# A change to a kernel

A Trainium2 kernel in raw Bass. Each change is traced through the code before it is run; then its result is given, and at the end why.

## The inputs

From the reference program:

~~~python
D_MODEL = 1024
BATCH = 1
SEQ = 512
DEPTH = 1
DEC_BATCH = 1
DEC_SEQ = 32
PAST_LEN = 128
CHUNK = 64
Q_BLOCK = 128
H_A = 8
DH_A = 64
WA = H_A * DH_A
H_B = 8
DK_B = 64
DV_B = 128
QK_B = H_B * DK_B
V_B = H_B * DV_B
CONV_W = 4
CONV_DIM = 2 * QK_B + V_B
N_GROUPS = 4
EXPERTS_PER_GROUP = 8
N_EXPERTS = N_GROUPS * EXPERTS_PER_GROUP
TOP_K = 2
D_EXPERT = 512
MOE_BLOCK = 128
EPS = 1e-6
IN_SPLITS = (WA, WA, WA, H_A, QK_B, QK_B, V_B, H_B, H_B, V_B, D_MODEL, D_MODEL)
D_IN = 3 * WA + H_A + 2 * QK_B + V_B + 2 * H_B + V_B + 2 * D_MODEL
kernel_name = "fox_gdn_hier_moe_streaming_step"
_drawn_inputs = setup_inputs
def setup_inputs(seed: int = 0) -> dict:
    key = jax.random.key(seed)
    ks = jax.random.split(key, 32)
    f32 = jnp.float32
    L = DEPTH
    def nrm(k, shape, scale):
        return jax.random.normal(k, shape, f32) * scale
    def gain(k, shape):
        return 1.0 + 0.05 * jax.random.normal(k, shape, f32)
    dt = jnp.exp(jax.random.uniform(ks[13], (L, H_B), f32, math.log(0.001), math.log(0.1)))
    return {
        "x_prompt": nrm(ks[0], (BATCH, SEQ, D_MODEL), 1.0),
        "x_sample": nrm(ks[1], (DEC_BATCH, DEC_SEQ, D_MODEL), 1.0),
        "cache_fox_k": nrm(ks[2], (L, DEC_BATCH, PAST_LEN, H_A, DH_A), 1.0),
        "cache_fox_v": nrm(ks[3], (L, DEC_BATCH, PAST_LEN, H_A, DH_A), 1.0),
        "cache_fox_logf": jax.nn.log_sigmoid(1.0 + jax.random.normal(ks[4], (L, DEC_BATCH, PAST_LEN, H_A), f32)),
        "state_gdn": nrm(ks[5], (L, DEC_BATCH, H_B, DK_B, DV_B), 0.1),
        "state_gdn_conv": nrm(ks[6], (L, DEC_BATCH, CONV_W - 1, CONV_DIM), 1.0),
        "g_mix": gain(ks[7], (L, D_MODEL)),
        "w_in": nrm(ks[8], (L, D_MODEL, D_IN), D_MODEL ** -0.5),
        "b_f": 1.0 + 0.1 * jax.random.normal(ks[9], (L, H_A), f32),
        "g_qnorm": gain(ks[10], (L, DH_A)),
        "g_knorm": gain(ks[11], (L, DH_A)),
        "w_conv": nrm(ks[12], (L, CONV_W, CONV_DIM), CONV_W ** -0.5),
        "a_log": jnp.log(jax.random.uniform(ks[14], (L, H_B), f32, 1.0, 16.0)),
        "dt_bias": dt + jnp.log(-jnp.expm1(-dt)),
        "g_onorm": gain(ks[15], (L, DV_B)),
        "b_gate": nrm(ks[16], (L, 2 * D_MODEL), 0.1),
        "w_br_a": nrm(ks[17], (L, WA, D_MODEL), WA ** -0.5),
        "w_br_b": nrm(ks[18], (L, V_B, D_MODEL), V_B ** -0.5),
        "w_out": nrm(ks[19], (L, D_MODEL, D_MODEL), D_MODEL ** -0.5),
        "g_ffn": gain(ks[20], (L, D_MODEL)),
        "w_grp": nrm(ks[21], (L, D_MODEL, N_GROUPS), D_MODEL ** -0.5),
        "b_grp": nrm(ks[22], (L, N_GROUPS), 0.01),
        "w_exp": nrm(ks[23], (L, D_MODEL, N_EXPERTS), D_MODEL ** -0.5),
        "b_exp": nrm(ks[24], (L, N_EXPERTS), 0.01),
        "w_e1": nrm(ks[25], (L, N_EXPERTS, D_MODEL, D_EXPERT), D_MODEL ** -0.5),
        "w_e3": nrm(ks[26], (L, N_EXPERTS, D_MODEL, D_EXPERT), D_MODEL ** -0.5),
        "w_e2": nrm(ks[27], (L, N_EXPERTS, D_EXPERT, D_MODEL), D_EXPERT ** -0.5),
    }
def setup_inputs(seed=0):
    import zlib
    import numpy as np
    out = dict(_drawn_inputs(seed))
    spreads = {}
    factors = {'b_grp': 2.777, 'b_exp': 4.275}
    for name, (base, spread) in spreads.items():
        noise = np.random.default_rng([zlib.crc32(name.encode()), seed]).standard_normal(out[name].shape)
        drawn = base * np.exp(spread * noise) if base else spread * noise
        out[name] = __import__('jax').numpy.asarray(drawn.astype(out[name].dtype))
    for name, factor in factors.items():
        out[name] = (out[name] * factor).astype(out[name].dtype)
    return out
~~~

## The kernel

This version passes the check below. Parts that the changes do not touch are left out, as marked.

~~~python
from contextlib import ExitStack
import concourse.bass as bass
from concourse import mybir
DT = mybir.dt
F32, F32R, I32, U32 = DT.float32, DT.float32r, DT.int32, DT.uint32
ALU = mybir.AluOpType
ACT = mybir.ActivationFunctionType
AX = mybir.AxisListType
D = 1024
KD = D // 128
NS, NP = 32, 512
NT = NS + NP
# ... lines 13 to 41 left out
C_GB = C_GA + D
# ... lines 43 to 47 left out
class Marks:
    def __init__(self, sem, names):
        self.sem, self.at, self.made = sem, {n: i + 1 for i, n in enumerate(names)}, 0
    def mark(self, ins, name):
        self.made += 1
        assert self.at[name] == self.made, (name, self.at[name], self.made)
# ... lines 54 to 57 left out
    def __init__(self, eng, sem, start=0):
        self.eng, self.sem, self.n = eng, sem, start
# ... lines 60 to 95 left out
    def sem(self, name, ctx=None):
        s = self.nc.alloc_semaphore(name=name)
        if ctx is None:
            self.stage_sems.append(s)
        return s
# ... lines 101 to 114 left out
def build(nc, ins, outs):
    k = Kernel(nc, ins, outs)
    k.chains = {}
    with k.top:
        for which in ("vector", "scalar"):
# ... lines 120 to 124 left out
        k.table = nc.dram_tensor("token_rows", [NT, D], F32).ap()
        k.ytok = nc.dram_tensor("choice_rows", [4 * NT, D // 2], F32).ap()
# ... lines 127 to 132 left out
        rows = k.top.enter_context(ExitStack())
        with ExitStack() as mixer:
# ... lines 135 to 141 left out
            with ExitStack() as k.stream_ctx:
# ... lines 143 to 173 left out
                k.x = k.sb("x_rows", [128, 5, D], F32, rows)
# ... lines 175 to 178 left out
def start(k):
# ... lines 180 to 197 left out
    x = k.sb("x_in", [128, 5, D], F32, k.stage)
    k.junk = k.sb("nt_sq", [128, D], F32, k.stage)
    stat = k.sb("nt_stat", [128, 3, 5], F32, k.stage)
    xn = k.sb("nt_xn", [128, 2, D], F32, k.stage)
    g_mix = k.sb("g_mix_rows", [128, D], F32, k.stage)
    junk, rt, rr = k.junk, stat[:, 1], stat[:, 2]
# ... lines 204 to 206 left out
    gain, zeroed = k.sem("nt_gain"), k.sem("nt_zeroed")
    rms = k.sem("nt_rms")
    normed = k.sem("nt_normed")
    moved = k.sem("nt_moved")
    hi_done = k.sem("nt_hi")
    lo_done = k.sem("nt_lo")
    with nc.Block() as block:
        @block.vector
        def _(v):
# ... lines 216 to 231 left out
            def normalise(t):
                c0, n = TILES[t]
                v.wait_ge(rms, t + 1)
                c(nc.vector.reciprocal(rr[0:n, t:t + 1], rt[0:n, t:t + 1]))
                if t >= 2:
                    v.wait_ge(moved, t - 1)
                nc.vector.scalar_tensor_tensor(out=xn[0:n, t % 2, :], in0=x[0:n, t, :], scalar=rr[0:n, t:t + 1],
# ... lines 239 to 252 left out
        def _(g):
# ... lines 254 to 258 left out
            g.memset(k.first_stream.raw[:, 0], 0.0).then_inc(zeroed, 1)
# ... lines 260 to 278 left out
        def _(sp):
            for t, (c0, n) in enumerate(TILES):
                src = i["x_sample"][0] if t == 0 else i["x_prompt"][0, 128 * (t - 1):128 * t, :]
                sp.dma_start(x[0:n, t, :], src).then_inc(x_loaded[t], 16)
                if t == 0:
                    sp.dma_start(g_mix[:], i["g_mix"].broadcast_to([128, D])).then_inc(gain, 16)
            sp.wait_ge(zeroed, 1)
# ... lines 286 to 307 left out
        def _(a):
            c = k.chain(a, "scalar")
            a.wait_ge(early, 1)
            def squares(t):
                c0, n = TILES[t]
                a.wait_ge(x_loaded[t], 16)
                c(nc.scalar.activation(junk[0:n, :], x[0:n, t, :], ACT.Square, accum_out=stat[0:n, 0, t:t + 1]))
                nc.scalar.activation(rt[0:n, t:t + 1], stat[0:n, 0, t:t + 1], ACT.Sqrt, bias=k.eps[0:n, :],
                                     scale=1.0 / D).then_inc(rms, 1)
            def high(t):
                c0, n = TILES[t]
                a.wait_ge(moved, t + 1)
                for b in range(2):
                    nc.scalar.activation(k.xhi[:, 4 * b:4 * b + 4, c0:c0 + n],
                                         k.bank[4 + 2 * (t % 2) + b][:, 0:4 * n].rearrange("p (k n) -> p k n", k=4),
                                         ACT.Copy).then_inc(hi_done, 1)
# ... lines 324 to 334 left out
        def _(pe):
            pe.wait_ge(ints, 1)
            for t, (c0, n) in enumerate(TILES):
# ... lines 338 to 340 left out
                for d in range(KD):
                    last = nc.tensor.transpose(k.bank[4 + 2 * (t % 2) + d // 4][:, (d % 4) * n:(d % 4) * n + n],
                                               xn[0:n, t % 2, 128 * d:128 * d + 128], k.ident[0:n, 0:n])
                last.then_inc(moved, 1)
# ... lines 345 to 352 left out
    k.rows = {"x": (k.xhi, k.xlo)}
# ... lines 354 to 357 left out
class Stream:
# ... lines 359 to 374 left out
        before = sum(1 for j in range(c) if self.emptier[j] == self.emptier[c])
# ... lines 376 to 390 left out
    def split_hi(self, a, c):
# ... lines 392 to 395 left out
        self.k.nc.scalar.activation(self.whi[:, c % OPS, 0:nk, :], self.raw[:, c % RAWS, 0:nk, :], ACT.Copy)\
# ... lines 397 to 439 left out
def convolved_projections(k):
# ... lines 441 to 445 left out
    with ExitStack() as ctx:
# ... lines 447 to 455 left out
        logged, rows, turned, copied = (k.sem("sm_" + n) for n in ("logged", "rows", "turned", "copied"))
# ... lines 457 to 468 left out
        with nc.Block() as block:
# ... lines 470 to 492 left out
            def _(pe):
                for d in range(KD):
                    s.part(pe, 0, 1, d)
                for c in range(NCC):
                    s.product(pe, c + 1)
                    if c == 4:
# ... lines 499 to 502 left out
                        last.then_inc(turned, 1)
# ... lines 504 to 508 left out
            def _(a):
# ... lines 510 to 514 left out
                c_(nc.scalar.activation(k.sm_coef[64:72, :], k.sm_coef[64:72, :], ACT.Copy, scale=-1.0))
                c_(nc.scalar.activation(k.gq[:], k.gq[:], ACT.Copy, scale=DH ** -0.5))
                s.split_hi(a, LEAD)
                for c in range(NCC):
# ... lines 519 to 522 left out
                    nc.scalar.activation(cin[:, c % 2, 3:3 + NS], s.bank(c + 1, 0)[:, 0:NS], ACT.Copy)
                    nc.scalar.activation(cin[:, c % 2, 6 + NS:6 + HALF], s.bank(c + 1, 0)[:, NS:HALF], ACT.Copy)\
# ... lines 525 to 527 left out
                    nc.scalar.activation(cin[:, c % 2, 6 + HALF:6 + NT], s.bank(c + 1, 1)[:, 0:HALF], ACT.Copy)\
# ... lines 529 to 539 left out
            def _(v):
# ... lines 541 to 553 left out
                for c in range(NCC):
# ... lines 555 to 559 left out
                    if c == 5:
                        v.wait_ge(turned, 1)
# ... lines 562 to 581 left out
class Norms:
    def __init__(self, k, name, items, sq, rt, pairs):
        self.k, self.items, self.sq, self.rt, self.pairs = k, items, sq, rt, pairs
        self.nsq, self.nrt, self.npairs = sq.shape[1], rt.shape[1], len(pairs)
        self.squared, self.summed, self.logged, self.rooted, self.scaled = (
            k.sem(f"{name}_{n}") for n in ("squared", "summed", "logged", "rooted", "scaled"))
    def square(self, g, j):
        T, c = self.items[j][0:2]
# ... lines 590 to 592 left out
        self.k.nc.gpsimd.tensor_tensor(self.sq[:, j % self.nsq, :], T[:, c, :], T[:, c, :], ALU.mult).then_inc(self.squared, 1)
    def sums(self, pe, group):
        for j in group:
            pe.wait_ge(self.squared, j + 1)
# ... lines 597 to 628 left out
    def scale(self, v, group):
        for j in group:
            T, c, f = self.items[j][0:3]
            v.wait_ge(self.rooted, j + 1)
            self.k.nc.vector.scalar_tensor_tensor(out=T[:, c, :], in0=T[:, c, :], scalar=f, in1=self.rt[:, j % self.nrt, :],
                                                  op0=ALU.mult, op1=ALU.mult).then_inc(self.scaled, 1)
def delta_net(k):
# ... lines 636 to 642 left out
    rows = lambda a: slice(64 * a, 64 * a + 64)
# ... lines 644 to 652 left out
    with ExitStack() as ctx:
# ... lines 654 to 680 left out
        sem = lambda name: k.sem("g_" + name)
# ... lines 682 to 686 left out
        zeroed, unit, blocks_in, solved, flipped, back = (sem(n) for n in ("zeroed", "unit", "blocks_in", "solved", "flipped", "back"))
# ... lines 688 to 708 left out
        before, after = lambda t: S[:, (t + 1) % 2], lambda t: S[:, t % 2]
# ... lines 710 to 716 left out
        with nc.Block() as block:
            @block.sync
            def _(sp):
# ... lines 720 to 746 left out
                for r in range(1, 5):
                    for w, made, rows_out, gone in ((0, mt_m, k.mt_rows, mt_out), (1, at_m, k.at_rows, at_out)):
                        for a in A:
                            made.wait(sp, (r, a))
# ... lines 751 to 766 left out
                sp.wait_ge(zeroed, 2)
# ... lines 768 to 1132 left out
            def _(s):
                act = nc.scalar.activation
                def keep(name):
                    for c, h in fill.halves(name):
# ... lines 1137 to 1141 left out
                        act(dst, s_.bank(c, h)[:, 0:HALF], ACT.Copy if i < 4 else ACT.Silu).then_inc(s_.emptied_of(c), 1)
# ... lines 1143 to 1176 left out
                def keep_values(t, b):
                    w = width(t)
                    vT.wait(s, (t, b))
                    vgot.mark(act(vt[0:w, 512 * b:512 * b + 512], J[0:w, :], ACT.Copy), (t, b))
                def keep_inner(t):
                    w = width(t)
                    wsum.wait(s, t)
                    wgot.mark(act(inner(t)[:, :, 0:w], J[:, 0:4 * w].rearrange("p (u n) -> p u n", u=4), ACT.Copy, scale=-1.0), t)
                def keep_out(t):
                    w = width(t)
                    for a in A:
                        osum.wait(s, (t, a))
                        out.mark(act(k.yb[:, a::2, cols(t)], O[a][:, 0:4 * w].rearrange("p (u n) -> p u n", u=4), ACT.Copy),
# ... lines 1190 to 1216 left out
                for t in chunks:
                    low_m.wait(s, t)
                    lowa_c.mark(act(low[0:64], B[0][0:64, 0:256].rearrange("p (u n) -> p u n", u=8), ACT.Copy), t)
                    lowb_c.mark(act(low[64:128], B[1][64:128, 0:256].rearrange("p (u n) -> p u n", u=8), ACT.Copy), t)
# ... lines 1221 to 1223 left out
                    cross_c.mark(act(cross[64:128], B[4][64:128].rearrange("p (u n) -> p u n", u=8), ACT.Copy), t)
# ... lines 1225 to 1237 left out
            def _(g):
# ... lines 1239 to 1250 left out
                gp.memset(Xs[:], 0.0).then_inc(zeroed, 1)
                gp.memset(Xt[:], 0.0).then_inc(zeroed, 1)
# ... lines 1253 to 1333 left out
def head_rows(k):
# ... lines 1335 to 1352 left out
    with nc.Block() as block:
# ... lines 1354 to 1380 left out
        def _(pe):
# ... lines 1382 to 1384 left out
            def turn(t, bank, src, turned, copied):
# ... lines 1386 to 1390 left out
                last.then_inc(turned, 1)
# ... lines 1392 to 1467 left out
        def _(a):
# ... lines 1469 to 1474 left out
            def keep_values(t):
                n = TILES[t][1]
                a.wait_ge(tv, t + 1)
                nc.scalar.activation(vt[0:n, t, :], bv[t % 2][0:n, :], ACT.Copy).then_inc(vc, 1)
            def high(h):
                a.wait_ge(gate, h + 1)
                nc.scalar.activation(k.ybh[:, h, :], k.yb[:, h, :], ACT.Copy).then_inc(hi, 1)
            c = k.chain(a, "scalar")
            c(nc.scalar.activation(k.bgate[:], k.bgate[:], ACT.Copy, scale=0.5))
# ... lines 1484 to 1506 left out
def fox_heads(k):
# ... lines 1508 to 1524 left out
    masked, bias, biasc, score, biased, probs, scaled, turned, turnedc, out, outh, outl = (
        k.sem("f_" + n) for n in ("masked", "bias", "biasc", "score", "biased", "probs", "scaled", "turned", "turnedc",
                                  "out", "outh", "outl"))
    low_heads = k.sem("f_low_heads")
    S, T, O, Z = k.bank[2:4], k.bank[4:6], k.bank[6], k.bank[7]
    sides = [(a, f) for a in A for f in (slice(0, SK), slice(SK, NK))]
    with nc.Block() as block:
        @block.gpsimd
        def _(g):
            def mask(j):
# ... lines 1535 to 1537 left out
                if 0 < t < 4:
                    g.wait_ge(biased, j)
# ... lines 1540 to 1556 left out
        def _(pe):
# ... lines 1558 to 1568 left out
            def scores(j):
# ... lines 1570 to 1572 left out
                if j >= 1:
                    pe.wait_ge(biased, j)
# ... lines 1575 to 1579 left out
            def turn(j):
# ... lines 1581 to 1585 left out
                for a in A:
                    for i, (m0, mn) in enumerate(blocks):
                        last = nc.tensor.transpose(T[a][0:mn, i * n:i * n + n], pr[0:n, j % 2, a, m0:m0 + mn], k.ident[0:n, 0:n])
                last.then_inc(turned, 1)
# ... lines 1590 to 1616 left out
        def _(v):
# ... lines 1618 to 1628 left out
            def biases(j):
# ... lines 1630 to 1633 left out
                if j >= 2:
                    v.wait_ge(turned, j - 1)
# ... lines 1636 to 1641 left out
                nc.vector.tensor_scalar(st[0:n, 1, 2 * j:2 * j + 2], st[0:n, 0, 2 * j:2 * j + 2], -1.0, None, ALU.mult)\
                    .then_inc(biased, 1)
# ... lines 1644 to 1668 left out
        def _(a):
# ... lines 1670 to 1677 left out
            def spread(p, i):
                x, f = sides[i]
                a.wait_ge(bias, 4 * p + i + 1)
                if p >= 2 and i == 0:
                    a.wait_ge(biased, 5 * (p - 1))
                nc.scalar.activation(ncb[:, p % 2, x, f], Z[:, 0:f.stop - f.start], ACT.Copy).then_inc(biasc, 1)
            def exps(j):
                p, t = items[j]
                n, nk, blocks = sizes(t)
                a.wait_ge(biased, j + 1)
# ... lines 1688 to 1692 left out
            def copy(j):
                p, t = items[j]
                n, nk, blocks = sizes(t)
                a.wait_ge(turned, j + 1)
                if j >= 1:
                    a.wait_ge(out, j)
                for x in A:
                    if t == 0:
                        nc.scalar.activation(pT[:, x, 0:n], T[x][:, 0:n], ACT.Copy)
                        last = nc.scalar.activation(pT[0:NS, x, n:2 * n], T[x][0:NS, n:2 * n], ACT.Copy)
                    else:
                        last = nc.scalar.activation(pT[:, x, 0:nk], T[x][:, 0:nk], ACT.Copy)
                last.then_inc(turnedc, 1)
            def high(j):
# ... lines 1707 to 1709 left out
                nc.scalar.activation(k.yah[:, p, c0:c0 + n], O[:, 0:n], ACT.Copy).then_inc(outh, 1)
# ... lines 1711 to 1723 left out
def mixed_rows(k):
# ... lines 1725 to 1730 left out
    with nc.Block() as block:
# ... lines 1732 to 1758 left out
        def _(a):
            for c in range(KD):
# ... lines 1761 to 1771 left out
                nc.scalar.activation(mp[:, :, 0, c, :], prompt(c), ACT.Copy, scale=0.5)
                nc.scalar.activation(ms[:, 0, c, :], tmp[:, c % 2, 0:NS], ACT.Copy, scale=0.5).then_inc(high, 1)
# ... lines 1774 to 1795 left out
class OutStream:
# ... lines 1797 to 1812 left out
    def split_hi(self, a, j):
# ... lines 1814 to 1816 left out
        self.k.nc.scalar.activation(self.whi[:, j % KD, :], self.raw[:, j % KD, :], ACT.Copy).then_inc(self.hi, 1)
# ... lines 1818 to 1839 left out
ROW0 = [NP] + [128 * t for t in range(4)]
NL = 8 + NE
def expert_tensors(k):
    nc, ctx = k.nc, k.experts
    sem = lambda name: k.sem(name, ctx)
    k.w1, k.w3, k.w2 = [], [], []
    k.w1_loaded, k.w3_loaded, k.w2_loaded = ([sem(f"{w}_loaded{s}") for s in range(n)]
                                             for w, n in (("w1", RING + 1), ("w3", RING + 1), ("w2", RING)))
    for s in range(2):
        k.w1.append(k.sb(f"e_w1_{s}", [128, KD, FE], F32, k.rings))
        k.w3.append(k.sb(f"e_w3_{s}", [128, KD, FE], F32, k.rings))
        k.w2.append(k.sb(f"e_w2_{s}", [128, FE // 128, D], F32, k.rings))
    s, size = 2, 4 * KD * FE
    k.w1.append(k.over(f"e_w1_{s}", [128, KD, FE], F32, "late", 0))
    k.w3.append(k.over(f"e_w3_{s}", [128, KD, FE], F32, "late", size))
    k.w2.append(k.over(f"e_w2_{s}", [128, FE // 128, D], F32, "late", 2 * size))
    k.w1.append(k.over("e_w1_3", [128, KD, FE], F32, "late", 3 * size))
    k.w3.append(k.sb("e_w3_3", [128, KD, FE], F32, k.rings, high=True))
    k.halves = k.table.rearrange("t (two n) -> (t two) n", two=2)
    k.rest, k.begun, k.front = [sem(f"rest{i}") for i in range(3)], sem("b_begun"), [sem(f"front{i}") for i in range(2)]
    k.router_loaded, k.turned, k.copied = (sem(n) for n in ("router_loaded", "b_turned", "b_copied"))
    k.idx = k.sb("slot_token", [128, NB], I32, ctx)
    k.dst = k.sb("slot_target", [128, NB], I32, ctx)
    k.eid = k.sb("more_expert", [1, MORE], I32, ctx)
    k.nmore = k.sb("more_blocks", [1, 1], I32, ctx)
    k.wt = k.sb("token_weight", [128, 5, 2], F32, ctx)
    keep = lambda name, *dims: k.sb("c_" + name, [128] + list(dims), F32, ctx)
    k.lg, k.gm, k.em8, k.rank = keep("logits", 5, NL), keep("gmax", 5, 8), keep("emax", 5, 8), keep("rank", 2, 5)
    k.oh, k.iota, k.token, k.total = keep("oh", 2, 5, NE), keep("iota", NE), keep("token", 5), keep("total", NE)
    k.slots, k.half = keep("slots", 2 * SLOTS), keep("half", 2)
    k.last_tabled, k.cleared = sem("last_tabled"), sem("b_cleared")
    k.gain = k.sb("g_ffn_runs", [128, KD], F32, ctx)
    k.xn, k.xg = keep("xn", D), k.sb("b_rows", [128, RING, D // 2], F32, ctx)
    k.first_oh = k.over("c_first_oh", [128, 5, SLOTS], F32, "b_rows")
    k.sb("b_work", [128, D], F32, ctx)
    k.xT = k.over("b_xT", [128, KD, SLOTS], F32, "b_work")
    k.hm = k.over("b_hidden", [128, FE // 2], F32, "b_work", 4 * KD * SLOTS)
    k.hT = k.over("b_hiddenT", [128, 2, 128], F32, "b_work", 4 * KD * SLOTS + 2 * FE)
    k.xn_s = [k.over("c_xn_sample0", [128, D // 2], F32, "late", 16 * KD * FE),
              k.over("c_xn_sample1", [128, D // 2], F32, "b_work", 4 * KD * SLOTS)]
    k.joined = sem("b_joined")
    k.early = lambda name, *dims, dt=F32: k.within("c_" + name, [128] + list(dims), dt, "e_w3_3", size)
    k.wr, k.br, k.gcol = k.early("w_router", KD, NL), k.early("b_router", NL), k.early("g_ffn_cols", KD)
def load_router(k, sp):
    with k.nc.allow_non_contiguous_dma(reason="router columns"):
        for dst, src in ((k.wr[:, :, 0:GROUPS], k.i["w_grp"][0].rearrange("(k p) n -> p k n", p=128)),
                         (k.wr[:, :, 8:], k.i["w_exp"][0].rearrange("(k p) n -> p k n", p=128)),
                         (k.gcol[:], k.i["g_ffn"][0].rearrange("(k p) -> p k", p=128)),
                         (k.br[:, 0:GROUPS], k.i["b_grp"].broadcast_to([128, GROUPS])),
                         (k.br[:, 8:], k.i["b_exp"].broadcast_to([128, NE])),
                         (k.gain[:], k.i["g_ffn"][0].rearrange("(p k) -> p k", k=KD))):
            sp.dma_start(dst, src).then_inc(k.router_loaded, 16)
def expert_matrix(k, name, e):
    src = k.i[name]
    return src[0, e] if isinstance(e, int) else src[0, bass.ds(e, 1)].rearrange("o r n -> (o r) n")
def load_weights(k, sp, name, tiles, loaded, e, slot):
    src = expert_matrix(k, name, e).rearrange("(p k) n -> p (k n)", p=128)
    sp.dma_start(tiles[slot][:].rearrange("p k n -> p (k n)"), src).then_inc(loaded[slot], 16)
def load_up(k, sp, e, slot):
    load_weights(k, sp, "w_e1", k.w1, k.w1_loaded, e, slot)
    load_weights(k, sp, "w_e3", k.w3, k.w3_loaded, e, slot)
def load_half(k, sp, name, tile, part, e, loaded):
    src = expert_matrix(k, name, e).rearrange("(p k) n -> p (k n)", p=128)
    half = slice(2048 * part, 2048 * part + 2048)
    sp.dma_start(tile[:].rearrange("p k n -> p (k n)")[:, half], src[:, half]).then_inc(loaded, 16)
def load_down_half(k, sp, e, slot, part, loaded):
    src = expert_matrix(k, "w_e2", e).rearrange("(a p b) n -> p a (b n)", a=2, p=128)
    sp.dma_start(k.w2[slot][:].rearrange("p (a b) n -> p a (b n)", a=2)[:, part], src[:, part]).then_inc(loaded, 16)
def load_down(k, sp, e, slot):
    src = expert_matrix(k, "w_e2", e).rearrange("(a p b) n -> p a (b n)", a=2, p=128)
    sp.dma_start(k.w2[slot][:].rearrange("p (a b) n -> p a (b n)", a=2), src).then_inc(k.w2_loaded[slot], 16)
# ... lines 1911 to 1917 stand in the diff
    both, run, tmp = T("both", 3, NE), T("run", 2, NE), T("tmp", NE)
    r1, b1 = [T(f"rank_oh{j}", 2 * SLOTS) for j in range(2)], T("blk_oh", 2, NE)
    made, padded, zeroed, based, weighed, added0, added1, squared, rms, tabled, turned, moved, scored, biased, chosen, \
        counted, ranked, listed, projected, columns, inverted, k.picked, k.normed = (k.sem("c_" + n) for n in (
            "made", "padded", "zeroed", "based", "weighed", "added0", "added1", "squared", "rms", "tabled", "turned", "moved",
            "scored", "biased", "chosen", "counted", "ranked", "listed", "projected", "columns", "inverted", "picked", "normed"))
    sums = both[:, 0:2, :].rearrange("p a e -> p (a e)")
    other, scaled = T("first_other", SLOTS), T("first_scaled", 1)
    k.tabled, placed = tabled, k.sem("c_placed")
    P, TA, TB, L, C, S = k.bank[0:2], k.bank[2], k.bank[3], k.bank[4:6], k.bank[6], k.bank[7]
    slot = lambda i: i % 2 if i < 4 else 2
    tiles = [(i, t, TILES[t][0], TILES[t][1]) for i, t in enumerate(ORDER)]
    def on_sync(sp):
        for j in (2 * KD - 2, 2 * KD - 1):
            o.load(sp, j)
        sp.wait_ge(padded, 2)
        load_router(k, sp)
        for e in range(2):
            load_up(k, sp, e, e)
            load_down(k, sp, e, e)
        sp.wait_ge(projected, 2)
        load_weights(k, sp, "w_e1", k.w1, k.w1_loaded, 2, 2)
        sp.wait_ge(projected, 4)
        load_weights(k, sp, "w_e3", k.w3, k.w3_loaded, 2, 2)
        sp.wait_ge(projected, 5)
        load_down(k, sp, 2, 2)
# ... lines 1944 to 1949 stand in the diff
        g.memset(k.br[:], NEG).then_inc(padded, 1)
        g.iota(iN[:], pattern=[[1, NE]], base=0, channel_multiplier=0).then_inc(made, 1)
        g.iota(sN[:].rearrange("p (a g r) -> p a g r", a=2, r=SPREAD), pattern=[[0, 2], [1, SLOTS // SPREAD], [SLOTS // SPREAD, SPREAD]],
               base=0, channel_multiplier=0).then_inc(made, 1)
        g.iota(token_i[:], pattern=[[256, 5]], base=-256 - 2 * NT, channel_multiplier=2).then_inc(made, 1)
        g.wait_ge(made, 3)
        g.iota(token_i[:, 0:1], pattern=[[0, 1]], base=2 * NP - 2 * NT, channel_multiplier=2).then_inc(made, 1)
        for j in (2 * KD - 2, 2 * KD - 1):
            o.split_lo(g, j)
# ... lines 1959 to 1965 stand in the diff
        g.wait_ge(tabled, 64)
    def on_scalar(a):
        def move(i, n, h, bank):
            m = 2 * i + h
            a.wait_ge(turned, m + 1)
            if m >= 3:
                a.wait_ge(scored, m - 2)
            nc.scalar.activation(xT[m % 3][:, :, 0:n], bank[:, 0:4 * n].rearrange("p (k n) -> p k n", k=4), ACT.Copy)\
                .then_inc(moved, 1)
        c = k.chain(a, "scalar")
        for j in (2 * KD - 2, 2 * KD - 1):
            o.split_hi(a, j)
        a.wait_ge(zeroed, 1)
        for i, t, c0, n in tiles:
            a.wait_ge(added0, i + 1)
            nc.scalar.activation(junk[0:n, :], k.x[0:n, t, 0:512], ACT.Square, accum_out=s0[0:n, t:t + 1]).then_inc(squared, 1)
            a.wait_ge(squared, i + 1)
        move(0, tiles[0][3], 0, TA)
        for s in range(1, RING):
            nc.scalar.activation(k.xg[:, s, :], k.striu[:, 0:1].broadcast_to([128, D // 2]), ACT.Copy).then_inc(k.cleared, 1)
        a.wait_ge(based, 1)
        for i, t, c0, n in tiles:
            if i >= 1:
                move(i, n, 0, TA)
            a.wait_ge(added1, i + 1)
            c(nc.scalar.activation(junk[0:n, :], k.x[0:n, t, 512:], ACT.Square, accum_out=s1[0:n, t:t + 1]))
            nc.scalar.activation(rt[0:n, t:t + 1], s1[0:n, t:t + 1], ACT.Sqrt, bias=s0[0:n, t:t + 1],
# ... lines 1993 to 2003 stand in the diff
                    last = nc.scalar.activation(xn_s[h][0:n, :].rearrange("n (k p) -> n p k", k=4), rows[:, :, 4 * h:4 * h + 4],
                                                ACT.Copy, scale=rr[0:n, t:t + 1])
                last.then_inc(k.normed, 1)
    def on_tensor(pe):
        def turn(i, t, n, h, bank):
            if h == 0:
                pe.wait_ge(added0, 5 if i == 0 else i + 1)
            else:
                pe.wait_ge(added1, i + 1)
            if i >= 1:
                pe.wait_ge(moved, 2 * i + h - 1)
            for d in range(4):
                last = nc.tensor.transpose(bank[:, d * n:d * n + n], k.x[0:n, t, 512 * h + 128 * d:512 * h + 128 * d + 128],
                                           k.ident[0:n, 0:n])
            last.then_inc(turned, 1)
        def score(i, n, h):
            pe.wait_ge(moved, 2 * i + h + 1)
            if h == 0:
                pe.wait_ge(weighed, 1)
                if i >= 2:
                    pe.wait_ge(biased, i - 1)
            for d in range(4):
                last = nc.tensor.matmul(L[i % 2][0:n, 0:NL], xT[(2 * i + h) % 3][:, d, 0:n], k.wr[:, 4 * h + d, :],
                                        start=(h == 0 and d == 0), stop=(h == 1 and d == 3))
            last.then_inc(scored, 1)
        def count(i, n):
            pe.wait_ge(chosen, i + 1)
            if i >= 1:
                pe.wait_ge(ranked, i)
                nc.tensor.matmul(C[0:n, 0:NE], k.ones[:, 0:n], run[:, i % 2, :], start=True, stop=False)
            nc.tensor.matmul(C[0:n, 0:NE], k.striu[0:n, 0:n], both[0:n, slot(i), :], start=(i == 0), stop=True).then_inc(counted, 1)
        def place(i, n):
            pe.wait_ge(ranked, i + 1)
            for j in range(2):
                at = 2 * NE * (i == 4) + NE * j
                last = nc.tensor.matmul(S[:, at:at + NE], r1[j][0:n, :], b1[0:n, j, :],
                                        start=(i in (0, 4) and j == 0), stop=(i >= 3 and j == 1))
            last.then_inc(listed, 1)
        def first_rows(i):
            t, n = tiles[i][1], tiles[i][3]
            pe.wait_ge(columns, i + 1)
            for h in range(2):
                last = nc.tensor.matmul(TA[64 * h:64 * h + 64, :], k.first_oh[0:n, t, :], k.x[0:n, t, 512 * h:512 * h + 512],
                                        start=(i == 0), stop=(i == 4))
            if i == 4:
                last.then_inc(placed, 1)
        def project(i, chunks):
            if i >= 2:
                pe.wait_ge(added1, i - 1)
            return o.second_half(pe, P[i % 2], tiles[i][1], i == 0, chunks)
        project(0, range(KD)).then_inc(projected, 1)
        for i, t, c0, n in tiles:
            turn(i, t, n, 0, TA)
            if i < 4:
                project(i + 1, range(KD // 2))
            if i >= 1:
                count(i - 1, tiles[i - 1][3])
            score(i, n, 0)
            turn(i, t, n, 1, TB)
            if i == 0:
                project(1, range(KD // 2, KD)).then_inc(projected, 1)
            if 1 <= i < 4:
                place(i - 1, tiles[i - 1][3])
            score(i, n, 1)
            if 1 <= i < 4:
                project(i + 1, range(KD // 2, KD)).then_inc(projected, 1)
        place(3, tiles[3][3])
        first_rows(0)
        first_rows(1)
        count(4, tiles[4][3])
        pe.wait_ge(chosen, 6)
# ... lines 2075 to 2078 left out
    def on_vector(v):
        c = k.chain(v, "vector")
        V.memset(s0[:], 0.0).then_inc(zeroed, 1)
# ... lines 2082 to 2092 left out
        for i, t, c0, n in tiles:
            V.tensor_tensor(k.x[0:n, t, 0:512], k.x[0:n, t, 0:512], k.bank[2 + t][0:n, :], ALU.add).then_inc(added0, 1)
        v.wait_ge(made, 4)
# ... lines 2096 to 2099 left out
        V.tensor_tensor(k.wr[:], k.wr[:], k.gcol[:].unsqueeze(2).broadcast_to([128, KD, NL]), ALU.mult).then_inc(weighed, 1)
        v.wait_ge(squared, 5)
        V.tensor_scalar(s0[:], s0[:], 1.0 / D, EPS, ALU.mult, ALU.add).then_inc(based, 1)
# ... lines 2103 to 2121 left out
        for i, t, c0, n in tiles:
            rows = slice(0, n)
            v.wait_ge(projected, i + 1)
            V.tensor_tensor(k.x[rows, t, 512:], k.x[rows, t, 512:], P[i % 2][rows, :], ALU.add).then_inc(added1, 1)
            if i >= 1:
                ranks(i - 1)
            v.wait_ge(rms, i + 1)
            V.reciprocal(rr[rows, t:t + 1], rt[rows, t:t + 1]).then_inc(inverted, 1)
            v.wait_ge(inverted, i + 1)
            v.wait_ge(scored, 2 * i + 2)
            V.scalar_tensor_tensor(out=k.lg[rows, t, :], in0=L[i % 2][rows, 0:NL], scalar=rr[rows, t:t + 1],
                                   in1=k.br[rows, :], op0=ALU.mult, op1=ALU.add).then_inc(biased, 1)
            v.wait_ge(biased, i + 1)
# ... lines 2135 to 2147 left out
            V.tensor_tensor(both[rows, slot(i), :], k.oh[rows, 0, t, :], k.oh[rows, 1, t, :], ALU.add).then_inc(chosen, 1)
            v.wait_ge(chosen, i + 1)
# ... lines 2150 to 2152 left out
            else:
                op.then_inc(chosen, 1)
# ... lines 2155 to 2160 left out
        v.wait_ge(placed, 1)
# ... lines 2162 to 2168 left out
def expert_blocks(k):
# ... lines 2170 to 2175 left out
    to = k.sb("b_target", [128, 1], I32, ctx)
    spare = k.sb("b_spare", [SLOTS, 4], F32, ctx)
    xg = k.xg
    xT, hm, hT = k.xT, k.hm, k.hT
    y = k.over("b_y", [128, D // 2], F32, "late", 16 * KD * FE)
    T = lambda name, *dims: k.sb("m_" + name, [128] + list(dims), F32, ctx)
    which, second, target = T("sums", 2 * NE), T("second", NE), T("target", NE)
    gd, e2, gs, wa = T("gdiff", 5, GROUPS), T("e2", 5), T("gsum", 5), T("wa", 5)
    full, ov, oi, ob = T("full", further - 1), T("over", NE), T("cum", 2, NE), T("before", NE)
    obr, q, s_ = T("obr", 10), T("q", 10), T("s", 10)
# ... lines 2186 to 2189 left out
    blk, more, tv = T("blk", 10), T("more", 10), T("tokens", 2, 5)
# ... lines 2191 to 2194 left out
    nothing = k.over("b_nothing", [128, D // 2], F32, "c_xn", 2 * D)
    ohw = T("last_weight", 2, 5)
    other = k.over("m_other", [128, 2 * SLOTS], F32, "c_xn", past)
    b1 = k.over("m_blk_oh", [128, 10, MORE], F32, "c_xn", past)
    cmpj, ejf = k.over("m_cmpj", [128, MORE, NE], F32, "c_xn"), T("ejf", MORE)
    names = ("index", "first", "up", "silu", "hidden", "hturned", "hcopied", "down", "out")
    turned, copied = k.turned, k.copied
# ... lines 2202 to 2204 left out
    blank, blanked, weighed, last_made, last_turned, last_kept, last_in, finished = (k.sem("m_" + n) for n in (
        "blank", "blanked", "weighed", "last_made", "last_turned", "last_kept", "last_in", "finished"))
# ... lines 2207 to 2210 left out
    S, M, X = k.bank[7], k.bank[6], (k.bank[0], k.bank[5])
# ... lines 2212 to 2214 left out
    def fetch(g, b, half, n, prev):
        wait(g, turned, prev + 1)
# ... lines 2217 to 2248 left out
    def products(pe, b, u, nu, d2, nd, half, m, own=False, ahead=None, halves=False):
        if own:
            turn(pe, b, half, m).then_inc(turned, 1)
        pe.wait_ge(copied, 2 * b + 1)
        wait(pe, hidden, b)
        for bank, w, loaded, made in ((1, k.w1, k.w1_loaded, first), (2, k.w3, k.w3_loaded, up)):
# ... lines 2255 to 2257 left out
            for d in range(KD):
# ... lines 2259 to 2262 left out
                for a in range(2):
                    last = nc.tensor.matmul(k.bank[bank][sl[a], 0:FH], xT[:, d, :], w[u][:, d, FH * a:FH * a + FH],
# ... lines 2265 to 2267 left out
            last.then_inc(made, 1)
        if ahead is not None:
            turn(pe, b + 1, *ahead).then_inc(turned, 1)
# ... lines 2271 to 2284 left out
    def scalar_part(a, b, u, nu, d2, nd, half, m, own=False, ahead=None, halves=False):
# ... lines 2286 to 2290 left out
        nc.scalar.activation(y[:], k.bank[4][:], ACT.Copy).then_inc(out, 1)
    def columns(v, b, a):
        if a == 0:
            v.wait_ge(turned, b + 1)
            wait(v, up, b)
        f = slice(4 * a, 4 * a + 4)
        nc.vector.tensor_tensor(xT[:, f], X[a][:, 0:4 * SLOTS].rearrange("p (k s) -> p k s", k=4),
# ... lines 2298 to 2345 left out
    yrows = k.over("y_rows", [128, 5, 2, D], F32, "late", 6 * KD * FE)
    whole = k.ytok.rearrange("(m two) n -> m (two n)", two=2)
    def load_rows(eng):
        eng.wait_ge(all_in, 1)
        for m, t in enumerate(ORDER):
            for j in range(2):
                c0, rows = NT * j + ROW0[t], TILES[t][1]
# ... lines 2353 to 2434 left out
    def on_tensor(pe):
# ... lines 2436 to 2451 left out
        turn_first().then_inc(turned, 1)
# ... lines 2453 to 2455 left out
        pe.wait_ge(weighed, 1)
# ... lines 2457 to 2475 left out
    def on_scalar(a):
# ... lines 2477 to 2480 left out
        def beside(b):
            if b == NE - 2:
                a.wait_ge(last_turned, 1)
                nc.scalar.activation(last_rows[:, 1:5, :], k.bank[6][:].rearrange("p (t n) -> p t n", t=4), ACT.Copy)
                nc.scalar.activation(last_rows[:, 0, 0:NS], k.bank[7][:, 0:NS], ACT.Copy).then_inc(last_kept, 1)
                for t in ORDER[2:]:
                    n = TILES[t][1]
                    last = nc.scalar.activation(weigh[0:n, t, 0:n], k.ident[0:n, 0:n], ACT.Copy, scale=k.wt[0:n, t, 1:2])
                last.then_inc(weighed, 1)
        run_blocks(a, scalar_part, beside)
    def on_vector(v):
# ... lines 2492 to 2503 left out
                c(V.tensor_tensor(gs[:], gs[:], wa[:], ALU.mult))
                c(V.reciprocal(k.wt[:, :, 0], gs[:]))
                c(V.tensor_tensor(k.wt[:, :, 1], k.wt[:, :, 0], e2[:], ALU.mult))
                c(V.tensor_scalar(full[:], k.iota[:, 1:further], float(SLOTS), None, ALU.mult))
                c(V.tensor_tensor(cmpt[:], k.total[:].unsqueeze(2).broadcast_to([128, NE, further - 1]),
                                  full[:].unsqueeze(1).broadcast_to([128, NE, further - 1]), ALU.is_gt))
                c(V.tensor_reduce(ov[:], cmpt[:], AX.X, ALU.add))
            if b == 1:
                c(V.tensor_copy(oi[:, 0], ov[:]))
                cur, step = 0, 1
                while step < NE:
                    c(V.tensor_copy(oi[:, 1 - cur, 0:step], oi[:, cur, 0:step]))
                    c(V.tensor_tensor(oi[:, 1 - cur, step:], oi[:, cur, step:], oi[:, cur, 0:NE - step], ALU.add))
                    cur, step = 1 - cur, 2 * step
                assert cur == 1
                c(V.tensor_tensor(ob[:], oi[:, 1], ov[:], ALU.subtract))
            if b == 2:
                c(V.tensor_tensor(tmp[:], k.oh[:].rearrange("p j t e -> p (j t) e"),
                                  ob[:].unsqueeze(1).broadcast_to([128, 10, NE]), ALU.mult))
                c(V.tensor_reduce(obr[:], tmp[:], AX.X, ALU.add))
                c(V.tensor_tensor(cmpq[:], pairs(k.rank[:]).unsqueeze(2).broadcast_to([128, 10, further - 1]),
                                  full[:].unsqueeze(1).broadcast_to([128, 10, further - 1]), ALU.is_ge))
                c(V.tensor_reduce(q[:], cmpq[:], AX.X, ALU.add))
                c(V.scalar_tensor_tensor(out=s_[:], in0=q[:], scalar=-float(SLOTS), in1=pairs(k.rank[:]),
                                         op0=ALU.mult, op1=ALU.add))
                c(V.scalar_tensor_tensor(out=blk[:], in0=q[:], scalar=-1.0, in1=obr[:], op0=ALU.add, op1=ALU.add))
                c(V.tensor_scalar(more[:], q[:], 0.5, None, ALU.is_gt))
                c(V.tensor_tensor(tv[:], more[:].rearrange("p (j t) -> p j t", j=2),
                                  k.token[:].unsqueeze(1).broadcast_to([128, 2, 5]), ALU.mult))
            def ranked(j):
                return V.tensor_tensor(r1[:], k.slots[:].unsqueeze(1).broadcast_to([128, 5, 2 * SLOTS]),
                                       s_[:, 5 * j:5 * j + 5].unsqueeze(2).broadcast_to([128, 5, 2 * SLOTS]), ALU.is_equal)
            if b == 3:
                c(V.tensor_tensor(b1[:], k.iota[:, 0:MORE].unsqueeze(1).broadcast_to([128, 10, MORE]),
                                  blk[:].unsqueeze(2).broadcast_to([128, 10, MORE]), ALU.is_equal))
                c(V.tensor_tensor(b1[:], b1[:], pairs(tv[:]).unsqueeze(2).broadcast_to([128, 10, MORE]), ALU.mult))
                ranked(0).then_inc(coded, 1)
            if b == 5:
                v.wait_ge(listed, 1)
                ranked(1).then_inc(coded, 1)
            if b == 6:
                v.wait_ge(listed, 2)
                c(V.tensor_tensor(cmpj[:], oi[:, 1].unsqueeze(1).broadcast_to([128, MORE, NE]),
                                  k.iota[:, 0:MORE].unsqueeze(2).broadcast_to([128, MORE, NE]), ALU.is_le))
                c(V.tensor_reduce(ejf[:], cmpj[:], AX.X, ALU.add))
                c(V.tensor_copy(k.eid[:], ejf[0:1, :]))
                V.memset(nothing[:], 0.0).then_inc(blank, 1)
                c(V.tensor_copy(which[:, 0:2 * MORE], M[:, 0:2 * MORE]))
                V.scalar_tensor_tensor(out=k.idx[:, NE:], in0=which[:, 0:MORE], scalar=k.half[:, 0:1],
                                       in1=which[:, MORE:2 * MORE], op0=ALU.add, op1=ALU.add)
                c(aim(which, MORE, k.dst[:, NE:]))
                V.tensor_copy(k.nmore[:], oi[0:1, 1, NE - 1:NE]).then_inc(planned, 1)
            if b in (NE - 4, NE - 3):
                if b == NE - 4:
                    v.wait_ge(blanked, 16)
                    c(V.tensor_tensor(ohw[:], k.oh[:, :, :, NE - 1], k.wt[:].rearrange("p t j -> p j t"), ALU.mult))
                for t in range(3) if b == NE - 4 else range(3, 5):
                    V.tensor_scalar(last_oh[:, t, :], k.slots[:], k.rank[:, 0, t:t + 1], ohw[:, 0, t:t + 1],
                                    ALU.is_equal, ALU.mult)
                    c(V.tensor_scalar(other[:], k.slots[:], k.rank[:, 1, t:t + 1], ohw[:, 1, t:t + 1],
                                      ALU.is_equal, ALU.mult))
                    last = V.tensor_tensor(last_oh[:, t, :], last_oh[:, t, :], other[:], ALU.add)
                    if t < 4:
                        c(last)
                    else:
                        last.then_inc(last_made, 1)
        columns(v, 0, 0)
        columns(v, 0, 1)
        V.tensor_tensor(gd[:], k.lg[:, :, 0:GROUPS], k.gm[:, :, 0:1].broadcast_to([128, 5, GROUPS]), ALU.subtract)
        V.tensor_tensor(e2[:], k.em8[:, :, 1], k.em8[:, :, 0], ALU.subtract).then_inc(diffs, 1)
        c(V.tensor_copy(which[:], S[:, 0:2 * NE]))
        c(V.tensor_tensor(which[:], which[:], S[:, 2 * NE:4 * NE], ALU.add))
        aim(which, NE, k.dst[:, 0:NE]).then_inc(targets, 1)
        v.wait_ge(k.tabled, 64)
        run_blocks(v, vector_part, beside)
        def add_choice(m, j, before):
            t = ORDER[m]
            rows = TILES[t][1]
            v.wait_ge(k.got[2 * m + j], 16)
            if before:
                v.wait_ge(added, before)
            V.scalar_tensor_tensor(out=k.x[0:rows, t, :], in0=yrows[0:rows, t, j, :], scalar=k.wt[0:rows, t, j:j + 1],
                                   in1=k.x[0:rows, t, :], op0=ALU.mult, op1=ALU.add).then_inc(added, 1)
        def finish(m):
            t = ORDER[m]
            rows = TILES[t][1]
            v.wait_ge(last_in, m + 1)
            v.wait_ge(added, 2 * m + 2 if m < 2 else m + 3)
            for a in range(2):
                f = slice(512 * a, 512 * a + 512)
                V.tensor_tensor(k.x[0:rows, t, f], k.x[0:rows, t, f], END[m][a][0:rows, :], ALU.add).then_inc(finished, 1)
        for m in range(2):
            add_choice(m, 0, 0)
            add_choice(m, 1, 2 * m + 1)
        add_choice(2, 0, 0)
        finish(0)
        finish(1)
        add_choice(3, 0, 0)
        finish(2)
        add_choice(4, 0, 0)
        finish(3)
        finish(4)
    return on_sync, on_gpsimd, on_scalar, on_tensor, on_vector
def choices_and_experts(k):
    choices, experts = project_and_choose(k), expert_blocks(k)
    with k.nc.Block() as block:
        @block.sync
        def _(sp):
            choices[0](sp)
            experts[0](sp)
        @block.gpsimd
        def _(g):
            choices[1](g)
            experts[1](g)
        @block.scalar
        def _(a):
            choices[2](a)
            experts[2](a)
        @block.tensor
        def _(pe):
            choices[3](pe)
            experts[3](pe)
        @block.vector
        def _(v):
            choices[4](v)
            experts[4](v)
_INS = ["x_prompt", "x_sample", "cache_fox_k", "cache_fox_v", "cache_fox_logf", "state_gdn", "state_gdn_conv", "g_mix",
        "w_in", "b_f", "g_qnorm", "g_knorm", "w_conv", "a_log", "dt_bias", "g_onorm", "b_gate", "w_br_a", "w_br_b",
        "w_out", "g_ffn", "w_grp", "b_grp", "w_exp", "b_exp", "w_e1", "w_e3", "w_e2"]
_OUTS = {"y_p": (1, NP, D), "y_s": (1, NS, D)}
for _s, _n in (("p", NP), ("s", NS)):
    _OUTS.update({"k_" + _s: (1, 1, _n, H, DH), "v_" + _s: (1, 1, _n, H, DH), "logf_" + _s: (1, 1, _n, H),
                  "state_" + _s: (1, 1, H, DH, DV), "conv_" + _s: (1, 1, CONV_W - 1, CONV_CH)})
def kernel(**inputs):
    import numpy as _np
    import concourse.bacc as _bacc
    from concourse.bass_utils import run_bass_kernel_spmd as _run
    nc = _bacc.Bacc("TRN2", target_bir_lowering=False, num_devices=1, dynamic_dma_scratch_size=4096)
    arrays, ins, outs = {}, {}, {}
    for name in _INS:
        a = _np.ascontiguousarray(inputs[name])
        arrays["in_" + name] = a
        ins[name] = nc.dram_tensor("in_" + name, a.shape, F32, kind="ExternalInput").ap()
    for name, shape in _OUTS.items():
        outs[name] = nc.dram_tensor("out_" + name, shape, F32, kind="ExternalOutput").ap()
    build(nc, ins, outs)
    r = _run(nc, [arrays], core_ids=[0])
    return tuple(r.results[0]["out_" + name] for name in _OUTS)
~~~

## The check

Each version is built for the chip and then run in the instruction-level simulator with its race detector on. The run must end, and the outputs must be finite and agree with the reference within bounds. A version can fail by a data race, a semaphore race, a deadlock, NaN or inf, wrong values, a read of memory that it has not written, or a refusal by the build. The simulator fills memory that was never written with NaN and refuses most reads of bytes that still belong to an earlier tile.

## Change 1, to the kernel above

~~~diff
--- before.py
+++ after.py
@@ -1911,7 +1911,7 @@
 def project_and_choose(k):
     nc, o = k.nc, k.out_stream
     V, T = nc.vector, k.early
-    xn, xn_s, junk, xT = k.xn, k.xn_s, k.xn_s[1], [T(f"xT{m}", 4, 128) for m in range(3)]
+    xn, xn_s, junk, xT = [k.xn, T("xn_odd", D)], k.xn_s, k.xn_s[1], [T(f"xT{m}", 4, 128) for m in range(3)]
     s0, s1, rt, rr = T("sum0", 5), T("sum1", 5), T("root", 5), T("rms", 5)
     iN, sN, token_i = T("iota_i", NE, dt=I32), T("slot_i", 2 * SLOTS, dt=I32), T("token_i", 5, dt=I32)
     gi, gf, pen, em, ei, ef = T("gidx", 8, dt=U32), T("gsel", 1), T("penalty", GROUPS), T("em", NE), T("eidx", 8, dt=U32), T("esel", 2)
@@ -1944,6 +1944,7 @@
         load_weights(k, sp, "w_e1", k.w1, k.w1_loaded, 3, 3)
         sp.wait_ge(k.normed, 5)
         sp.wait_ge(k.picked, 1)
+        sp.wait_ge(tabled, 16 * 4)
         load_weights(k, sp, "w_e3", k.w3, k.w3_loaded, 3, 3)
     def on_gpsimd(g):
         g.memset(k.wr[:], 0.0).then_inc(padded, 1)
@@ -1959,7 +1960,7 @@
         for i, t, c0, n in tiles:
             g.wait_ge(k.normed, i + 1)
             if i < 4:
-                g.dma_start(k.table[ROW0[t]:ROW0[t] + n, :], xn[0:n, :]).then_inc(tabled, 16)
+                g.dma_start(k.table[ROW0[t]:ROW0[t] + n, :], xn[i % 2][0:n, :]).then_inc(tabled, 16)
             else:
                 for h in range(2):
                     g.dma_start(k.table[ROW0[t]:ROW0[t] + n, 512 * h:512 * h + 512], xn_s[h][0:n, :]).then_inc(k.last_tabled, 16)
@@ -1993,11 +1994,11 @@
                                  scale=1.0 / D).then_inc(rms, 1)
             move(i, n, 1, TB)
             a.wait_ge(inverted, i + 1)
-            if 1 <= i < 4:
-                a.wait_ge(tabled, 16 * i)
+            if 2 <= i < 4:
+                a.wait_ge(tabled, 16 * (i - 1))
             rows = k.x[0:n, t, :].rearrange("n (p k) -> n p k", k=KD)
             if i < 4:
-                nc.scalar.activation(xn[0:n, :].rearrange("n (k p) -> n p k", k=KD), rows, ACT.Copy,
+                nc.scalar.activation(xn[i % 2][0:n, :].rearrange("n (k p) -> n p k", k=KD), rows, ACT.Copy,
                                      scale=rr[0:n, t:t + 1]).then_inc(k.normed, 1)
             else:
                 for h in range(2):
~~~

### Trace

1. The hunks in order.
   - `xn` becomes the list `[k.xn, T("xn_odd", D)]`; `T` is `k.early`, so the second tile lies inside `e_w3_3`.
   - The sync queue gains `sp.wait_ge(tabled, 16 * 4)` before the `w_e3` load into slot 3.
   - The table DMA reads `xn[i % 2]`.
   - The scalar wait goes from `tabled >= 16 * i` for i = 1..3 to `tabled >= 16 * (i - 1)` for i = 2, 3. The activation writes `xn[i % 2]`.

2. Does the new tile fit in `e_w3_3`? `size = 4*KD*FE` is 16384 bytes per partition, with FE 512. In bytes:
   - Router tiles: `wr` 1280, `br` 160, `gcol` 32, together 1472.
   - `xT` 3 × 2048 = 6144, giving 7616.
   - `s0, s1, rt, rr` 80, giving 7696.
   - `iN` 128, `sN` 512 (SLOTS is 64 from the 64-row `first_rows` output), `token_i` 20, giving 8356.
   - `gi` 32, `gf` 4, `pen` 16, `em` 128, `ei` 32, `ef` 8, giving 8576.
   - `both` 384, `run` 256, `tmp` 128, giving 9344.
   - `r1` 1024, `b1` 256, giving 10624.
   - `other` 256, `scaled` 4, giving 10884.
   - The added `xn_odd` 4096, giving 14980.

   That leaves 1404 bytes. The body of `within` is left out; padding each of about thirty tiles to 32 bytes would add under 900. The sum fits.

3. Are the operands legal, and written before being read? `xn[i % 2][0:n, :]` is a float32 SBUF tile of 1024 columns, written by ScalarE and read by a GpSimd-queue DMA, the same form as `k.xn`. For i = 1, `normed` reaches 2 only when the activation has written `xn_odd`; the DMA waits `normed >= 2`. For i = 3 it waits `normed >= 4`. Each tile is written under its own name before its read. The four-way unpacking still has four values.

4. Can the late `w_e3` load overwrite `xn_odd` while a table DMA still reads it? The four DMAs with i < 4 add 16 each, so `tabled` tops out at 64; tile 4 uses `last_tabled`. `sp.wait_ge(tabled, 16 * 4)` therefore needs every increment of all four, and that total is not ambiguous. Could it deadlock? The DMAs depend on `normed` 1..4, which precede the `normed >= 5` already awaited on that queue. No cycle arises among the printed waits.

5. What orders reuse of the two tiles? Scalar, by hand:
   - i = 0: no `tabled` wait; writes `xn[0]`, `normed` 1. GpSimd issues DMA 0, which reads `xn[0]`.
   - i = 1: no `tabled` wait; writes `xn[1]`, `normed` 2. GpSimd waits only `normed >= 2`, then issues DMA 1. Nothing has required DMA 0 to be complete.
   - i = 2: `a.wait_ge(tabled, 16)`, then rewrites `xn[0]`.
   - i = 3: `a.wait_ge(tabled, 32)`, then rewrites `xn[1]`.

6. Does `tabled >= 16` at i = 2 mean DMA 0 is finished? Both DMAs increment the same semaphore and both can be in flight. The Trainium skill's DMA page says a DMA's 16 comes from up to 16 engines finishing independently, and that with two DMAs in flight on one semaphore a wait for the first multiple can pass on early completions from the second. Ten increments from DMA 0 with six from DMA 1 make 16 while part of `xn[0]` is still being read.

7. Does the common GpSimd queue close that gap? The same page says DMAs through one engine are not ordered in completion, and nothing orders the 16 engines. Issue order gives no answer. Another wait might order DMA 0 before DMA 1: the GpSimd loop holds only `g.wait_ge(k.normed, i + 1)`, and the i = 1 scalar path waits on `added1`, `turned`, `scored` and `inverted`, none fed by `tabled`. The new sync wait is for 64 and comes later.

8. In the earlier code, `a.wait_ge(tabled, 16 * i)` from i = 1 held DMA 1 behind the completion of DMA 0, so only one table DMA was outstanding and each threshold had one meaning. The change removes that chain. At i = 3, threshold 32 has the same ambiguity, since DMA 2 may already be in flight beside DMA 1.

9. Weighing: space, legality, the late overwrite and deadlock all close. The open fault is the wait at i = 2, which increments of DMA 0 and DMA 1 can meet in mixture. The possible overwrite of `xn[0]` under DMA 0 follows from that same wait. Because the ambiguity lies in the ordering itself and not only in one timing, a semaphore race is the expected first report; on a chip, completion of DMA 0 long before DMA 1 is the only way it could go unnoticed.

Verdict before the run: it fails with a semaphore race (chance of passing: 12 in 100).

### Result

The version failed with a semaphore race.

~~~text
SemaphoreRace: Activation (I-9059) waits for semaphore $172 c_tabled >= 16, which can be met by Pool (I-8683) (incremented it to 16) and also by Pool (I-8685) (incremented it to 32): on hardware the wait may pass after either.
~~~

## Trying a fix

Step 6 found it: Activation's `c_tabled >= 16` on $172 is the i = 2 wait, and Pool I-8683 and I-8685 are likely DMA 0 and DMA 1. Step 8's threshold 32 shares the slip. Ordering each table DMA after its predecessor's completion on GpSimd cures both, leaving ScalarE's early write.

~~~diff
--- before.py
+++ after.py
@@ -1961,4 +1961,6 @@
             g.wait_ge(k.normed, i + 1)
             if i < 4:
+                if i >= 1:
+                    g.wait_ge(tabled, 16 * i)
                 g.dma_start(k.table[ROW0[t]:ROW0[t] + n, :], xn[i % 2][0:n, :]).then_inc(tabled, 16)
             else:
~~~

DMA i now starts only after all 16 * i earlier increments, so the uncounted ones come after those counted by the scalar waits for 16 and 32. The totals of 64 stay, and both buffers still let ScalarE write tile i + 1 under DMA i. A cycle is unlikely: each DMA needs only earlier DMAs and `normed`. The remaining risk is the placement of `xn_odd` in `e_w3_3` through the left-out `within`, which the first fault could have hidden. Chance of passing: 88 in 100.

The patched version passed the check.

The run confirms the cause: with DMA i held behind `tabled >= 16 * i`, no race is reported; the patched version was not run on a chip. The patch cures the fault and keeps both `xn` buffers, but orders more than needed: no two of DMAs 0 to 3 may overlap, and the GpSimd queue waits for each of them before it issues the next. A semaphore per buffer, in the DMA, the scalar wait and the waits for 64, would keep that overlap. The two in the message are DMA 0 and DMA 1: they are the only ones on `tabled` that can be issued before the wait at i = 2 has passed, since DMA 2 needs the `normed` that follows it.

## Why change 1 failed

The deciding rule is the Trainium skill's DMA page: one semaphore per in-flight slot, since a later DMA's engine completions can fill an earlier one's count. A count shared by DMAs is safe only if each uncounted increment is ordered after the wait or after the increments that it counted.

On a chip (not run) scalar could overwrite `xn[0]` while DMA 0 still reads it, giving wrong table rows. The kernel before the change held each of i = 1 to 3 on `tabled >= 16 * i`, so one DMA on `tabled` was outstanding at a time.

The trace in hindsight. Steps 5 and 6 decided it.

Step 9 is false where it says DMA 0 finishing "long before DMA 1 is the only way it could go unnoticed": it is enough that DMA 0 is done before the i = 2 write, by any margin. Step 8's "only one table DMA was outstanding" holds only for the DMAs on `tabled`: tile 4's two table DMAs, on `last_tabled`, were issued without a wait for DMA 3 before the change too.

The space sum in step 2 recounts to 14980 of 16384 bytes, 1404 left; its fit rested on the left-out body of `within`, and the patched version, which keeps both `xn` tiles, settles that doubt by passing. The threshold 32 at i = 3, step 8's second ambiguity, is not in the message; in the patched version DMA 2 starts only after DMA 0 and DMA 1 have completed, which removes it.

To carry over. When a change double-buffers a DMA's source and relaxes the wait between DMAs, check whether two of them can now be in flight on one semaphore; a threshold meant for the earlier one then needs a semaphore per buffer, or to be raised to the total of all the DMAs that can be issued on it by then, or an order that starts the later DMA only after the wait on that threshold, or only after the DMAs which that wait counts have completed.
